# A change to a kernel

A Trainium2 kernel in raw Bass. Each change is traced through the code before it is run; then its result is given, and at the end why.

## The inputs

From the reference program:

~~~python
D_MODEL = 1024
BATCH = 1
SEQ = 1024
DEPTH = 1
DEC_BATCH = 8
DEC_SEQ = 1
PAST_LEN = 4096
PAGE_SIZE = 128
N_GROUPS = 4
W_GRP = D_MODEL // N_GROUPS
HEAD_DIM = 64
H_A = W_GRP // HEAD_DIM
H_C = W_GRP // HEAD_DIM
H_M = 4
HEAD_DIM_M = W_GRP // H_M
G_B = 4
GB_DIM = W_GRP // G_B
CHUNK = 128
QBLK = 128
C_PAIRS = ((128, 1), (512, 4), (2048, 16))
C_WIN = 2048
N_MEM = 256
N_BUCKETS = 32
MAX_DIST = 2048
CONV_W = 3
D_FF = ((8 * D_MODEL // 3 + 127) // 128) * 128
FORGET_BIAS_MEAN = 2.0
EPS = 1e-6
NEG = -1e30
PROJ_WIDTHS = (W_GRP, W_GRP, W_GRP, H_A, W_GRP, W_GRP, W_GRP, W_GRP, W_GRP, W_GRP)
D_IN = sum(PROJ_WIDTHS)
kernel_name = 'hybrid_fox_sgu_dilated_mem_decoder_step'
_drawn_inputs = setup_inputs
def setup_inputs(seed: int = 0) -> dict:
    key = jax.random.key(seed)
    ks = iter(jax.random.split(key, 40))
    def nrm(shape, scale=1.0):
        return scale * jax.random.normal(next(ks), shape, jnp.float32)
    n_pages = PAST_LEN // PAGE_SIZE
    n_used = DEC_BATCH * n_pages
    n_pool = n_used + (n_used + 3) // 4
    cw = min(C_WIN, PAST_LEN)
    page_table = jax.random.permutation(next(ks), n_pool)[:n_used].reshape(DEC_BATCH, n_pages).astype(jnp.int32)
    return {
        'x_prompt': nrm((BATCH, SEQ, D_MODEL)),
        'x_sample': nrm((DEC_BATCH, DEC_SEQ, D_MODEL)),
        'mem_prompt': nrm((BATCH, N_MEM, D_MODEL)),
        'cache_a_k': nrm((DEPTH, n_pool, PAGE_SIZE, H_A, HEAD_DIM)),
        'cache_a_v': nrm((DEPTH, n_pool, PAGE_SIZE, H_A, HEAD_DIM)),
        'cache_a_logf': jax.nn.log_sigmoid(FORGET_BIAS_MEAN + nrm((DEPTH, n_pool, PAGE_SIZE, H_A))),
        'cache_c_k': nrm((DEPTH, DEC_BATCH, cw, H_C, HEAD_DIM)),
        'cache_c_v': nrm((DEPTH, DEC_BATCH, cw, H_C, HEAD_DIM)),
        'cache_mem_k': nrm((DEPTH, DEC_BATCH, N_MEM, H_M, HEAD_DIM_M)),
        'cache_mem_v': nrm((DEPTH, DEC_BATCH, N_MEM, H_M, HEAD_DIM_M)),
        'state_ffn_conv': nrm((DEPTH, DEC_BATCH, CONV_W - 1, 2 * D_FF)),
        'page_table': page_table,
        'norm_mix': 1.0 + nrm((DEPTH, D_MODEL), 0.02),
        'w_in': nrm((DEPTH, D_MODEL, D_IN), D_MODEL ** -0.5),
        'b_forget': FORGET_BIAS_MEAN + nrm((DEPTH, H_A), 0.5),
        'qk_gain': 1.0 + nrm((DEPTH, 6, HEAD_DIM), 0.02),
        'w_spatial': nrm((DEPTH, G_B, CHUNK, CHUNK), CHUNK ** -0.5),
        'b_spatial': 1.0 + nrm((DEPTH, G_B, CHUNK), 0.1),
        'rel_bias': nrm((N_BUCKETS, H_C), 0.1),
        'norm_mem': 1.0 + nrm((DEPTH, D_MODEL), 0.02),
        'w_mem_kv': nrm((DEPTH, D_MODEL, 2 * W_GRP), D_MODEL ** -0.5),
        'norm_out': 1.0 + nrm((DEPTH, D_MODEL), 0.02),
        'w_out': nrm((DEPTH, D_MODEL, D_MODEL), D_MODEL ** -0.5),
        'norm_ffn': 1.0 + nrm((DEPTH, D_MODEL), 0.02),
        'w_up': nrm((DEPTH, D_MODEL, 2 * D_FF), D_MODEL ** -0.5),
        'conv_w': nrm((DEPTH, CONV_W, 2 * D_FF), CONV_W ** -0.5),
        'conv_b': nrm((DEPTH, 2 * D_FF), 0.02),
        'w_down': nrm((DEPTH, D_FF, D_MODEL), D_FF ** -0.5),
    }
def setup_inputs(seed=0):
    import zlib
    import numpy as np
    out = dict(_drawn_inputs(seed))
    spreads = {}
    factors = {'norm_mix': 2.825,
     'norm_mem': 2.837,
     'norm_out': 3.573,
     'norm_ffn': 2.936,
     'conv_b': 5.106}
    for name, (base, spread) in spreads.items():
        noise = np.random.default_rng([zlib.crc32(name.encode()), seed]).standard_normal(out[name].shape)
        drawn = base * np.exp(spread * noise) if base else spread * noise
        out[name] = jnp.asarray(drawn.astype(out[name].dtype))
    for name, factor in factors.items():
        out[name] = (out[name] * factor).astype(out[name].dtype)
    return out
~~~

## The kernel

This version passes the check below. Parts that the changes do not touch are left out, as marked.

~~~python
import math
import numpy as np
import concourse.bass as bass
from concourse import mybir
from concourse.alu_op_type import AluOpType as ALU
from contextlib import ExitStack
P = 128
DM, SEQ, NSAMP, NMEM = 1024, 1024, 8, 256
COLS = NSAMP + SEQ
KC = DM // P
NT = SEQ // P
WG, HD, NH = 256, 64, 4
DFF = 2816
FT = DFF // P
# ... lines 15 to 21 left out
BLK = [(0, 512), (512, 260), (772, 512), (1284, 512), (1796, 512)]
# ... lines 23 to 72 left out
def build(nc, t):
# ... lines 74 to 78 left out
    with ctx:
# ... lines 80 to 187 left out
        XP = {0: 0, 3: 1, 4: 2, 1: 3, 5: 4, 6: 5, 2: 6, 7: 7}
# ... lines 189 to 209 left out
        upr.append(at("upr1", [P, 7, 512], f32, o6 - 14336)[0])
# ... lines 211 to 224 left out
        HK = FT // 2
# ... lines 226 to 231 left out
        w_a = [at(f"wa{k}", [P, 512], f32, wa_off[k])[0] for k in range(HK)]
        w_b = [at(f"wb{k}", [P, 512], f32, set1 + 2048 * k)[0] for k in range(HK)]
        bh, bl, wh, wl, wr = [], [], [], [], []
        for n, o5 in enumerate((set0, set0 + 8256, set0 + 16512, spare)):
            h_, o6 = at(f"bh{n}", [P, H2], f32r, o5)
            bh.append(h_)
            h_, o6 = at(f"bl{n}", [P, H2], f32r, o6)
            bl.append(h_)
            h_, o6 = at(f"wh{n}", [P, 512], f32r, o6)
            wh.append(h_)
            wr.append(at(f"wr{n}", [P, 512], f32, o6)[0])
            h_, o6 = at(f"wl{n}", [P, 512], f32r, o6)
            wl.append(h_)
        xq0, o6 = at("xq0", [P, 4, H2], f32, A1 + 2 * 4128)
        assert o6 == A2
        xq1, o6 = at("xq1", [P, 4, H2], f32, conv0)
        xq2, o6 = at("xq2", [P, 4, H2], f32, o6)
# ... lines 249 to 276 left out
        def S(name):
            if name not in sems:
                sems[name] = ctx.enter_context(nc.semaphore(name))
            return sems[name]
# ... lines 281 to 288 left out
        WID = [w for _, w in BLK] + [512]
# ... lines 290 to 307 left out
        TOK = [(t["mem"][0:P], P, 9), (t["mem"][P:2 * P], P, 10), (t["x_sample"], NSAMP, 0)] + \
# ... lines 309 to 325 left out
        def chunk_turns():
            turns = {u: [] for u in range(-1, NU)}
            for b in range(1, 5):
                for kc in range(KC):
                    turns[UI[(b - 1, kc if kc < 4 else 7)]].append(POS[b] * KC + kc)
# ... lines 331 to 342 left out
        for u_ in range(NU):
            acc_ += k_room[u_]
            while n_ < NKP and acc_ * NKP >= (n_ + 1) * sum(k_room.values()) * 0.999:
                K_AT[u_].append(n_)
# ... lines 347 to 349 left out
        K_ASK = {u: [n + 4 for n in K_AT.get(u - 1, ()) if n + 4 < NKP] for u in range(NU)}
# ... lines 351 to 355 left out
        def load_pages(sp, pool, seq, group, slot, pages=range(4), dst=ring, sem="ring_ld"):
# ... lines 357 to 361 left out
        def ck_rows(cache, c, b0):
            if c == 0:
                v = cache[0, b0:b0 + 4, 1920:2048]
            elif c == 1:
# ... lines 366 to 370 left out
        cm = [(DIL, c, b0) for b0 in (0, 4) for c in range(3)] + [(MEMG, c, b0) for b0 in (0, 4) for c in range(2)]
        NCM = len(cm)
        def cm_load(sp, dst, i, sem, key):
            g, c, b0 = cm[i]
            if g == DIL:
                src = ck_rows(t["cache_c_" + key], c, b0)
                n = CROWS[c]
            else:
                src = t["cache_mem_" + key][0, b0:b0 + 4, c * P:(c + 1) * P].rearrange("b r h e -> r b (h e)")
                n = P
            sp.dma_start(dst[0:n], src).then_inc(sem, 16)
        HEADS = [(ATT, hh) for hh in range(NH)] + [(MEMG, 0), (MEMG, 2)] + [(DIL, hh) for hh in range(NH)]
        PAIR = [0, 0, 1, 1, 2, 3, 4, 4, 5, 5]
        PAIR_GROUP = [ATT, ATT, MEMG, MEMG, DIL, DIL]
        STEPS = len(HEADS) * NT
        VCOL = [slice(0, HD + 1), slice(HD + 1, 2 * HD + 2)]
        DORD = [4, 5, 6, 7, 0, 1, 2, 3]
        S3_, S1_, S2_, S4_, A11_, A12_, A22_ = range(7)
        PROD = [("P1", 0)]
        for p in range(FT):
            PROD += [("P5", p), ("P6", p), ("P2", p), ("P7", p)] + ([("P1", p + 1)] if p + 1 < FT else []) \
                + [("P4", p), ("P3", p)]
        p_no = {x: n + 1 for n, x in enumerate(PROD)}
        NPROD = len(PROD)
        slotX, slotY, slotW, slotF = [0], [1], [2], [3]
        for p in range(FT):
            slotX.append(slotF[p]); slotY.append(slotW[p]); slotW.append(slotX[p]); slotF.append(slotY[p])
        PHASE = ["P1", "P2", "P6", "P7", "P4", "P5", "P3"]
        NSTEP = len(PHASE) * HK
        def step_of(phase, k):
            return PHASE.index(phase) * HK + k
        def col_half(c):
            return slice(0, H2) if c == 0 else slice(H2, COLS)
        def operand(st):
            ph, k = PHASE[st // HK], st % HK
            f = k if ph in ("P1", "P6", "P7", "P5") else HK + k
# ... lines 407 to 424 stand in the diff
            SUM_BEFORE[step_of("P5", k_) - 2].append(("T1", k_))
            SUM_BEFORE[step_of("P3", k_) - 1].append(("S4", k_))
        SUM_BEHIND[26].append(("x12", 0))
# ... lines 428 to 435 stand in the diff
        def xq(mi, ni):
            return scr_x2[4 * mi:4 * mi + 4, :, col_half(ni)].rearrange("d p c -> p d c")
        OUT_AT = {"P2": (xq0, 0, 0), "P6": (xq1, 0, 1), "P7": (xq2, 1, 1), "P4": (xq0, 1, 0), "P5": (xq2, 1, 1), "P3": (xq1, 0, 1)}
        XT = [7, 6, 5, 4, 3, 2, 1, 0, "S"]
        SX = {0: 0, 2: 1, 3: 2, 1: 3}
        qdil = oN[:, :, WG:2 * WG]
        OCOL = {ATT: 0, DIL: WG, MEMG: 3 * WG}
        ALTERNATE = [7, 0, 6, 1, 5, 2, 4, 3]
        ALTERNATE_0 = [6, 0, 7, 1, 5, 2, 4, 3]
        PREP_TWO = {0: "k0", 2: "k1", 4: "q1", 6: "q0"}
        PREP_MEM = {0: "k0", 2: "q0", 6: "q1"}
        def two(H):
            return HEADS[H][0] != MEMG
        def prep_piece(H, s):
            if H + 1 >= len(HEADS):
                return None
            return (PREP_TWO if two(H + 1) else PREP_MEM).get(s)
        def gcol(H, r0):
            return ssx[r0:r0 + HD, 11 + HEADS[H][0]:12 + HEADS[H][0]]
        def nblk(g):
            return qtile(g) + 1 if two(g // NT) else 4
        def qtile(g):
            H, s = divmod(g, NT)
            return s if not two(H) else ALTERNATE_0[s] if H == 0 else ALTERNATE[s] if H + 1 < len(HEADS) else NT - 1 - s
        big_to = [0]
        for g_ in range(STEPS):
            big_to.append(big_to[-1] + (nblk(g_) > 4))
        FIRST = {"k0": 4, "k1": 5, "q1": 6, "q0": 7}
        prep_list = [(H, p) for H in range(len(HEADS)) for p in ((PREP_TWO if two(H) else PREP_MEM).values() if H else FIRST)]
        PN = {k: i + 1 for i, k in enumerate(prep_list)}
        def pbank(H, piece):
            return FIRST[piece] if H == 0 else 7 if (H, piece) == (1, "k0") else 3
        NVA = NSAMP * PAGES // 4
        NV = NVA + NCM
        def vset(k):
            if k < NVA:
# ... lines 472 to 481 left out
        for k_ in range(32, NVA):
            v_step[k_] = max(v_step[k_], M0 + 6)
        V_AT = {}
        for k_, g_ in enumerate(v_step):
            V_AT.setdefault(g_, []).append(k_)
# ... lines 487 to 494 left out
        H2_ORDER = [f for k_ in range(HK) for f in ((k_, HK + k_) if k_ >= 4 else (HK + k_,))]
# ... lines 496 to 498 left out
        def wb_total(k):
            return 16 * len(range(k % 4, 3 + NT, 4)) + 16 * (k // 4 + 1)
# ... lines 501 to 503 left out
        for k_ in range(NV):
            if vset(k_)[2]:
                SET_END[v_step[k_]] = SET_END.get(v_step[k_], []) + [(vset(k_)[0], k_)]
# ... lines 507 to 513 left out
        def _(sp):
            sp.dma_start(prm_a[:, :], t["prm"][:, 0:PR["gain"][1]]).then_inc(S("prm_ld"), 16)
            def w_load(q):
                b, kc = divmod(q, KC)
                b -= 1
                src = t["w_in"][0, kc * P:(kc + 1) * P, BLK[b][0]:BLK[b][0] + WID[b]] if b >= 0 else \
# ... lines 520 to 522 left out
                sp.dma_start(wst[:, q % 4, 0:WID[b]], src).then_inc(S(f"stage_ld{q % 4}"), 16)
# ... lines 524 to 540 left out
            def tok_load(i):
                src, n, _ = TOK[i]
# ... lines 543 to 546 left out
                sp.dma_start(tok[i % 4][0:n], src).then_inc(S(f"tok_ld{i % 4}"), 16)
# ... lines 548 to 585 left out
            def v_load(hp):
# ... lines 587 to 589 left out
                src = (o_va, o_vc, o_mv)[grp][:, c:c + 2 * HD].rearrange("(t p) e -> p t e", p=P)
                sp.dma_start(vst[:, par, 0:nk, 1:1 + 2 * HD], src).then_inc(S(f"v_ld{par}"), 16)
# ... lines 592 to 599 left out
            def toe_load(dst, row, sem):
                r = row + 3 if row else 0
                src = scr_r[r:r + 1, 0:SEQ]
                sp.dma_start(dst, bass.AP(src.tensor, src.offset, [[1, P], [1, SEQ]])).then_inc(S(sem), 16)
# ... lines 604 to 759 left out
                x2_store(d)
                if d == KC - 1:
                    sp.wait_ge(S("mv_lo"), 12)
                    sums_load(1)
                    plain_load(1)
                if 4 <= d + 3 < KC:
                    sp.wait_ge(S("wo_split"), d + 2)
                    sp.dma_start(wost(d + 3)[:, :, :], t["w_outL"][DORD[d + 3]]).then_inc(S(f"wgt_ld{(d + 3) % 2}"), 16)
            sp.wait_ge(S("stat"), KC + 1)
            sp.dma_start(scr_rs[0:KC * P].rearrange("(p c) -> p c", p=P), rstd_bc[:, 0:KC]).then_inc(S("pre_ld"), 16)
            sp.dma_start(scr_rs[KC * P:COLS].rearrange("(p c) -> p c", c=1), rstd_bc[P - NSAMP:P, KC:KC + 1]).then_inc(S("pre_ld"), 16)
            sp.wait_ge(S("pre_ld"), 80)
            sp.dma_start(rstd_bc[:, :], bass.AP(scr_rs.tensor, scr_rs.offset, [[0, P], [1, COLS]])).then_inc(S("mid_ld"), 16)
            def act_store(p):
                sp.wait_ge(S("gated"), p + 1)
                if p:
                    sp.wait_ge(S("act_st"), 16 * p)
                sp.dma_start(scr_act[p], va[:, :]).then_inc(S("act_st"), 16)
            def act_load(f, full=False):
                sp.wait_ge(S("act_st"), 16 * (f + 1))
                if f >= 4:
                    sp.wait_ge(S(f"stage_ld{f % 4}"), act_total(f - 4))
                c = slice(0, COLS if full else H2)
                sp.dma_start(act_t[f][:, c], scr_act[f, :, c]).then_inc(S(f"stage_ld{f % 4}"), 16)
            def act_load2(f):
                i = H2_ORDER.index(f)
                if i >= 4:
                    sp.wait_ge(S(f"x_ld{i % 4}"), h2_total(i - 4))
                if i == 0:
                    sp.wait_ge(S("act_st"), 16 * (FT - 1))
                if f == FT - 1:
                    sp.wait_ge(S("act_st"), 16 * FT)
                sp.dma_start(act_t[f][:, col_half(1)], scr_act[f, :, col_half(1)]).then_inc(S(f"x_ld{i % 4}"), 16)
            def down_w(mi, f):
                return dnL[f, :, 512 * mi:512 * mi + 512]
            def wa_load(k):
# ... lines 796 to 805 stand in the diff
                n = RING_NO[st]
                sp.wait_ge(S("p_done"), NPROD + st - 3)
                sp.dma_start(wr[st % 4][:, :], down_w(mi, HK + k)).then_inc(S(f"ring_ld{n % 4}"), 16)
            def x_quarter(i, dst, mi, ni):
                if i:
                    sp.wait_ge(S("y_ld"), 16 * i)
                sp.dma_start(dst[:, :, :], xq(mi, ni)).then_inc(S("y_ld"), 16)
            def y_store(ph, j):
                buf, mi, ni = OUT_AT[ph]
                sp.wait_ge(S("x2_add"), KC + 4 * EVICT.index(ph) + j + 1)
                sp.dma_start(t["o_yT"][:, 4 * mi + j, col_half(ni)], buf[:, j, :]).then_inc(S("y_out"), 16)
            for c in range(FT):
                if c + 2 < FT:
                    sp.wait_ge(S("p_done"), p_no["P7", c])
                    sums_load(c + 2)
                if c == 1:
                    sp.wait_ge(S("x2_st"), 16 * KC)
                if c:
                    act_store(c - 1)
                if c + 2 < FT:
                    sp.wait_ge(S("p_done"), p_no["P4", c])
                    plain_load(c + 2)
                if c == FT - 2:
                    sp.wait_ge(S("p_done"), p_no["P1", FT - 1])
                    for f in range(4):
                        act_load(f, True)
                    sp.wait_ge(S("p_done"), p_no["P5", FT - 1])
                    for k in range(8):
                        wa_load(k)
            sp.wait_ge(S("p_done"), p_no["P2", FT - 1])
            for f in range(4, 8):
                act_load(f)
            sp.wait_ge(S("p_done"), p_no["P7", FT - 1])
            for f in range(8, 16):
                act_load(f)
            sp.wait_ge(S("p_done"), p_no["P3", FT - 1])
            for k in range(8, HK):
                wa_load(k)
            for f in range(16, 21):
                act_load(f)
            for f in H2_ORDER[0:7]:
                act_load2(f)
# ... lines 848 to 855 stand in the diff
            x_quarter(0, xq0, 0, 0)
            for st in range(HK, NSTEP):
                ph, k = PHASE[st // HK], st % HK
                if st in RING_NO:
                    ring_load(st)
                if ph == "P2":
                    if k == 1:
# ... lines 863 to 869 stand in the diff
                if st == step_of("P6", 6):
                    sp.wait_ge(S("y_out"), 16 * 4)
                    x_quarter(3, xq0, 1, 0)
                if st == step_of("P5", 0):
                    for j in range(4):
                        y_store("P4", j)
                if st == step_of("P3", 3):
                    for j in range(4):
                        y_store("P5", j)
            for j in range(3):
                y_store("P3", j)
            for ch in range(2):
                sp.wait_ge(S("x2_add"), KC + 24 + ch)
                c0 = H2 + ch * HC
                sp.dma_start(t["o_yT"][:, 3, c0:c0 + HC], xq1[:, 3, ch * HC:(ch + 1) * HC]).then_inc(S("y_out"), 16)
            sp.wait_ge(S("out"), 48)
            sp.wait_ge(S("y_out"), 16 * 17)
        class PassTargets:
            def __init__(self, eng):
                self.eng, self.cur = eng, {}
            def wait(self, name, c):
                if c > self.cur.get(name, 0):
                    self.cur[name] = c
                    self.eng.wait_ge(S(name), c)
        def zview(k):
            return ps[0:rows(k), bank[k], :]
        def wait_zo_free(e, k):
            n = prompt_no[k]
            if n >= 4:
                m = [x for x in prompt_no if prompt_no[x] == n - 4][0]
                if m[0] == 2:
                    e.wait_ge(S("ob_ready"), m[1] + 1)
                done = sum(n_out[x[0]] for x in prompt_no if prompt_no[x] % 4 == n % 4 and prompt_no[x] < n and x[0] != 2)
                if done:
                    e.wait_ge(S(f"zo_out{n % 4}"), 16 * done)
        SBANK = lambda a: ps[:, 2 * a:2 * a + 2, :].rearrange("p b c -> p (b c)")
# ... lines 906 to 919 left out
        def _(pe):
# ... lines 921 to 965 left out
            def prep(H, piece):
                hp, i = PAIR[H], int(piece[1])
                src = (qst if piece[0] == "q" else kst)[:, hp % 2]
                bank_ = pbank(H, piece)
                if hp == 0:
                    src = qst0 if piece[0] == "q" else kst0
# ... lines 972 to 974 left out
                elif H > 0:
                    T_.wait("p_lo", PN[(H, piece)] - 1)
                nb = 2 if piece == "k0" and not two(H) else 4
                for j in range(nb):
                    m = pe.transpose(ps[:, bank_, j * P:(j + 1) * P], src[:, 4 * i + j, :], ident)
# ... lines 980 to 1026 left out
            def side_by_side(group):
                b = group[0][0]
                for kc in range(KC):
# ... lines 1030 to 1032 left out
                    for k in group:
# ... lines 1034 to 1042 left out
                        elif kc == KC - 1:
# ... lines 1044 to 1051 left out
            for u, k in enumerate(units):
# ... lines 1053 to 1068 left out
                for kc in range(KC):
# ... lines 1070 to 1082 left out
                    elif kc == KC - 1:
# ... lines 1084 to 1154 left out
            def turn(x):
# ... lines 1156 to 1167 left out
                for j in range(KC):
                    src = oS[:, j // 2, (j % 2) * P:(j % 2 + 1) * P] if tt == "S" else oN[:, tt, j * P:(j + 1) * P]
                    m = pe.transpose(OBANK(x, r)[:, j // 4, j % 4, :], src, ident[0:r, 0:r])
                m.then_inc(S("ot_pe"), 1)
            for g in range(STEPS + 3):
# ... lines 1173 to 1182 left out
                mine = V_AT.get(g, ())
# ... lines 1184 to 1284 left out
            T3 = lambda i: (hhi[:, i, half2], hlo[:, i, half2])
            B22 = lambda i: (hhi[:, 4 + i, half1], hlo[:, 4 + i, half1])
            T4 = lambda i: (hhi[:, 4 + i, half2], hlo[:, 4 + i, half2])
            def p1(p):
                pe.wait_ge(S("st_lo"), 3 * p + 1)
# ... lines 1290 to 1293 left out
                seven("P1", p, slotX[p], A11_, B11, True, (7,) * 4 if p == 0 else None)
            p1(0)
            for p in range(FT):
                f0 = p == 0
                pe.wait_ge(S("st_lo"), 3 * p + 2)
                if p:
                    pe.wait_ge(S("c_sum"), 5 * (p - 1) + 1)
                seven("P5", p, slotY[p], S1_, T1, True, (8,) * 4 if f0 else None)
                pe.wait_ge(S("st_lo"), 3 * p + 3)
                pe.wait_ge(S("copied"), 3 * p + 1)
                seven("P6", p, slotX[p], S2_, V, False, (9, 10, 12, 13) if f0 else None)
# ... lines 1305 to 1308 left out
                seven("P2", p, slotW[p], A12_, B21, True, (14, 14, 14, 15) if f0 else None)
# ... lines 1310 to 1316 left out
                seven("P7", p, slotX[p], S3_, T3, False)
# ... lines 1318 to 1320 left out
                seven("P4", p, slotX[p], A22_, T4, False, (11, 16, 19, 21) if f0 else None)
                pe.wait_ge(S("c_sum"), 5 * p + 2)
                seven("P3", p, slotY[p], S4_, B22, False)
            bank_of = [slotF[FT - 1], slotW[FT - 1], slotX[FT - 1], slotY[FT - 1]]
            def bank_free(ph, j):
                if ph == "P1":
                    pe.wait_ge(S("c_sum"), 5 * (FT - 1) + (-1, 1, 3, 4)[j])
                    return
                if ph == "P2":
                    pe.wait_ge(S("copied"), 3 * FT + j + 1)
                    return
                pe.wait_ge(S("x2_add"), KC + 4 * (PHASE.index(ph) - 2) + j + 1)
            FRESH = ("P1", "P6", "P5")
            for st in range(NSTEP):
                ph, k = PHASE[st // HK], st % HK
                n = st % 4
                pe.wait_ge(S("mv_lo"), MV0 + st + 1)
                pe.wait_ge(S("st_lo"), ST0 + st + 1)
                fresh = ph in FRESH
                for j in range(4):
# ... lines 1341 to 1343 left out
                    for ch in range(2):
# ... lines 1345 to 1347 left out
                        m = pe.matmul(out, lo_, bh[n][:, cs], start=False, stop=(k == HK - 1), skip_group_check=not fresh)
                        if k == HK - 1 and (j < 3 and ch == 1 or j == 3 and ch == 0 and st == NSTEP - 1):
# ... lines 1350 to 1352 left out
        def _(act):
# ... lines 1354 to 1365 left out
            def tok_square(i):
                _, n, c = TOK[i]
                act.wait_ge(S(f"tok_ld{i % 4}"), 16 * (i // 4 + 1))
# ... lines 1369 to 1406 left out
            def evict(u, k):
# ... lines 1408 to 1418 left out
                if b in COPY or b == 2:
                    if tt != "S":
                        wait_zo_free(act, k)
                    elif b == 1:
# ... lines 1423 to 1459 left out
            for u, k in enumerate(units[0:NU - 1]):
                evict(u, k)
# ... lines 1462 to 1568 left out
            evict(NU - 1, units[NU - 1])
            for g in range(STEPS + 4):
                for n, k in SET_END.get(g - 1, ()):
# ... lines 1572 to 1629 left out
            def scale_x2(d):
# ... lines 1631 to 1633 left out
                src = x2[:, XP[kc], :]
                act.activation(hgl[:, 0:COLS] if d == KC - 1 else src, src, ACT.Copy, scale=gain[:, 3, kc:kc + 1])\
                    .then_inc(S("hg"), 1)
            def x_high(dst, src):
                act.activation(dst, src, ACT.Copy).then_inc(S("mv_hi"), 1)
# ... lines 1639 to 1693 left out
            def u2_copy(c):
                act.wait_ge(S("p_done"), p_no["P6", c])
# ... lines 1696 to 1698 left out
            def u3_copy(c):
                act.wait_ge(S("p_done"), p_no["P7", c])
                copy_out(ug[:, half2], slotX[c])
            act.wait_ge(S("p_done"), p_no["P1", 0])
# ... lines 1703 to 1722 left out
            act.wait_ge(S("ms_pe"), 1)
            act.activation(rstd_bc[:, 0:KC + 1], ps[:, 6, 0:KC + 1], ACT.Sqrt, scale=1.0 / DM, bias=epsc[:, 0:1]).then_inc(S("ms_cp"), 1)
            u3_copy(0)
            w_vec(1)
            def tails(u, ft):
                act.activation(u10[:, ft, 0:2].unsqueeze(1), u[:, COLS - 2:COLS].unsqueeze(1), ACT.Copy)
                act.activation(u10[:, ft, 2:10].unsqueeze(1), u[:, 0:NSAMP].unsqueeze(1), ACT.Copy)
            def affine(dst, u, ft):
                act.activation(dst[:, NSAMP:COLS], u[:, NSAMP:COLS], ACT.Identity, scale=conv[:, 2, ft:ft + 1],
                               bias=conv[:, 3, ft:ft + 1]).then_inc(S("aff"), 1)
            def affine_g(p):
                act.wait_ge(S("c_sum"), 5 * p + 3)
                if p:
                    act.wait_ge(S("gated"), p)
                tails(ug, FT + p)
                affine(vg, ug, FT + p)
            def affine_a(p):
                act.wait_ge(S("c_sum"), 5 * p + 5)
                if p:
                    act.wait_ge(S("act_st"), 16 * p)
                tails(ua, p)
                affine(va, ua, p)
            def silu(p):
                act.wait_ge(S("tap"), 6 * p + 4)
                act.activation(vg[:, :], vg[:, :], ACT.Silu).then_inc(S("silu"), 1)
            def b_hi(st):
                ph, k = PHASE[st // HK], st % HK
                if st < 3:
                    act.wait_ge(S("p_done"), p_no["P3", FT - 2])
                elif st > 3:
                    act.wait_ge(S("p_done"), NPROD + st - 3)
                if ph in ("P1", "P2"):
                    f = k + (HK if ph == "P2" else 0)
                    act.wait_ge(S(f"stage_ld{f % 4}"), act_total(f))
                elif ph != "P7" and ph != "P3":
                    act.wait_ge(S("s_vec"), VEC_NO[{"P6": "T2", "P4": "T4", "P5": "T1"}[ph], k])
# ... lines 1759 to 1767 stand in the diff
                    act.wait_ge(S("s_vec"), VEC_NO["S1", k])
                act.activation(wh[st % 4][:, :], weight(st), ACT.Copy).then_inc(S("st_hi"), 1)
            def p1_copy(j):
                act.wait_ge(S("pair_done"), j + 1) if j < 3 else act.wait_ge(S("p_done"), NPROD + HK)
                b0 = 2 * (slotF, slotW, slotX, slotY)[j][FT - 1]
                act.activation(u_p1[:, j, :].rearrange("p (b c) -> p b c", b=2), ps[:, b0:b0 + 2, 0:HC], ACT.Copy)\
                    .then_inc(S("copied"), 1)
            for c in range(FT):
                more = c + 1 < FT
                if c:
                    if more:
                        w_plain(c + 1)
                    else:
                        b_hi(0)
                    affine_a(c - 1)
                    if more:
                        w_sums(c + 1)
                    else:
                        b_hi(1)
                    u2_copy(c)
                    if more:
                        w_vec(c + 1)
                    else:
                        w_hi(0)
                        w_hi(1)
                    silu(c - 1)
                    if not more:
                        b_hi(2)
                        w_hi(2)
                    u3_copy(c)
                if more:
                    act.wait_ge(S("p_done"), p_no["P1", c + 1])
                    act.wait_ge(S("c_sum"), 5 * c + 1)
                    copy_out(p1c[:, :], slotX[c + 1])
                affine_g(c)
            b_hi(3)
            w_hi(3)
# ... lines 1805 to 1815 stand in the diff
            def link(ins):
                chain[0] += 1
                ins.then_inc(S("dve_chain"), 1)
                dve.wait_ge(S("dve_chain"), chain[0])
            dve.memset(ssx[:, :], 1.0).then_inc(S("dve_set"), 1)
            dve.memset(fa[:, :], 0.0).then_inc(S("dve_set"), 1)
            dve.memset(epsc[:, :], EPS).then_inc(S("dve_set"), 1)
            dve.memset(lmask[:, :], 1.0).then_inc(S("dve_set"), 1)
            dve.wait_ge(S("dve_set"), 4)
            dve.memset(lmask[:, ::PAGES], 0.0).then_inc(S("dve_set"), 1)
            def tables():
                for s in (0, 2, 4):
                    link(dve.tensor_scalar(gq[:, s, :], gq[:, s, :], QSCALE, None, ALU.mult))
                dve.wait_ge(S("tab_ld"), 48)
                for j in range(3):
                    w = min(512, NR - 512 * j)
                    dve.wait_ge(S("rt_pe"), (1, 2, 6)[j])
                    dve.tensor_tensor(rtab[:, 512 * j:512 * j + w], ps[0:NH, (4, 7, 5)[j], 0:w], rtab[:, 512 * j:512 * j + w],
                                      ALU.add).then_inc(S("rtab"), 1)
                for c in range(3):
                    n = CROWS[c]
                    m = dve.tensor_scalar(bsamp[0:n, c, :], ps[0:n, 5, 256 + NH * c:256 + NH * c + NH],
                                          cv("lm")[0:n, c:c + 1], None, ALU.add)
                m.then_inc(S("rtab"), 1)
            dve.wait_ge(S("prm_ld"), 16)
            def split_lo(q):
                dve.wait_ge(S("w_hi"), q + 1)
                w = WAT[q // KC]
                dve.tensor_tensor(wlo[:, wslot(q), 0:w], wst[:, q % 4, 0:w], whi[:, wslot(q), 0:w].bitcast(f32),
                                  ALU.subtract).then_inc(S("w_split"), 1)
            def x_lo(i):
                dve.wait_ge(S("x_hi"), i + 1)
                c, w, kc, g = xwhere(i)
                dve.scalar_tensor_tensor(out=hlo[:, kc, c], in0=xslot(i), scalar=gain[:, g, kc:kc + 1],
                                         in1=hhi[:, kc, c].bitcast(f32), op0=ALU.mult, op1=ALU.subtract)\
                    .then_inc(S("x_split"), 1)
# ... lines 1852 to 2386 left out
            def x_low(dst, src, hi_, high=None):
                lows[0] += 1
                dve.wait_ge(S("mv_hi"), high or lows[0])
                dve.tensor_tensor(dst, src, hi_.bitcast(f32), ALU.subtract).then_inc(S("mv_lo"), 1)
# ... lines 2391 to 2411 left out
            def w_low(p, n, a, b):
                dve.wait_ge(S("st_hi"), 3 * p + n)
                dve.wait_ge(S("s_vec"), 2 * p + 2)
                dve.tensor_tensor(upl[p % 2][:, a:b, :], upr[p % 2][:, a:b, :], uph[p % 2][:, a:b, :].bitcast(f32), ALU.subtract).then_inc(S("st_lo"), 1)
# ... lines 2416 to 2477 left out
            def c11(p):
                dve.wait_ge(S("p_done"), p_no["P2", p])
# ... lines 2480 to 2494 left out
            def c21(p):
                dve.wait_ge(S("p_done"), p_no["P4", p])
                dve.scalar_tensor_tensor(out=c2(ug[:, half1]), in0=slot2(slotX[p]), scalar=-1.0, in1=c2(rstd_bc[:, half1]),
                                         op0=ALU.mult, op1=ALU.mult).then_inc(S("c_sum"), 1)
            def c12(p):
                dve.wait_ge(S("p_done"), p_no["P3", p])
# ... lines 2501 to 2520 left out
                dve.tensor_tensor(bl[st % 4][:, :], operand(st), bh[st % 4][:, :].bitcast(f32), ALU.subtract).then_inc(S("mv_lo"), 1)
            def w_lo(st):
                ph, k = PHASE[st // HK], st % HK
                dve.wait_ge(S("st_hi"), ST0 + st + 1)
                dve.tensor_tensor(wl[st % 4][:, :], weight(st), wh[st % 4][:, :].bitcast(f32), ALU.subtract).then_inc(S("st_lo"), 1)
            def ring_landed(st):
                n = RING_NO[st]
                dve.wait_ge(S(f"ring_ld{n % 4}"), ring_total(n))
                return wr[st % 4][:, :]
            def made(name, k):
                dve.wait_ge(S("s_vec"), VEC_NO[name, k])
            def summed(out, a, b, op):
                dve.tensor_tensor(out, a, b, op).then_inc(S("s_vec"), 1)
            def down_sum(name, k):
                top1, top2 = act_t[k][:, col_half(0)], act_t[k][:, col_half(1)]
                bot1, bot2 = act_t[HK + k][:, col_half(0)], act_t[HK + k][:, col_half(1)]
                wa, wb = w_a[k][:, :], w_b[k][:, :]
                if name == "T3":
                    if k >= 4:
                        i = H2_ORDER.index(k)
                        dve.wait_ge(S(f"x_ld{i % 4}"), h2_total(i))
                    else:
                        dve.wait_ge(S(f"stage_ld{k % 4}"), act_total(k))
                    i = H2_ORDER.index(HK + k)
                    dve.wait_ge(S(f"x_ld{i % 4}"), h2_total(i))
                    summed(top2, bot2, top2, ALU.subtract)
                if name == "T2":
                    made("T3", k)
                    dve.wait_ge(S("mv_lo"), MV0 + step_of("P1", k) + 1)
                    summed(top1, top1, top2, ALU.add)
                if name == "T4":
                    made("T2", k)
                    dve.wait_ge(S("mv_lo"), MV0 + step_of("P2", k) + 1)
                    summed(bot1, bot1, top1, ALU.subtract)
                if name == "T1":
                    made("T4", k)
# ... lines 2557 to 2563 stand in the diff
                    made("S3", k)
                    raw = ring_landed(step_of("P6", k))
                    summed(raw, raw, wa, ALU.subtract)
                if name == "S1":
                    made("S3", k)
                    raw = ring_landed(step_of("P4", k))
                    summed(wb, wb, raw, ALU.add)
                if name == "S2b":
                    dve.wait_ge(S("st_lo"), ST0 + step_of("P7", k) + 1)
                    summed(wa, wr[step_of("P4", k) % 4][:, :], wa, ALU.subtract)
                if name == "S4":
                    made("S2b", k)
                    raw = ring_landed(step_of("P3", k))
                    summed(raw, raw, wa, ALU.subtract)
                if name in ("x12", "x22", "x21"):
                    i, buf = {"x12": (2, xq1), "x22": (3, xq2), "x21": (4, xq0)}[name]
                    dve.wait_ge(S("y_ld"), 16 * i)
                    dve.wait_ge(S("copied"), 3 * FT + 4)
                    summed(buf[:, :, :], buf[:, :, :], u_p1[:, :, :], ALU.add)
            def evict(ph, j):
                e = EVICT.index(ph)
                end = (PHASE.index(ph) + 1) * HK
                dve.wait_ge(S("pair_done"), 3 * (e + 1) + j + 1) if j < 3 else dve.wait_ge(S("p_done"), NPROD + end)
                buf = OUT_AT[ph][0]
                if j == 0:
                    if ph == "P2":
                        dve.wait_ge(S("y_ld"), 16)
                    elif ph != "P5" and ph != "P3":
                        made({"P6": "x12", "P7": "x22", "P4": "x21"}[ph], 0)
                b0 = 2 * (slotF, slotW, slotX, slotY)[j][FT - 1]
                if ph == "P3" and j == 3:
                    dve.wait_ge(S("pair_done"), 3 * 7 + 1)
                    for ch in range(2):
                        if ch == 1:
                            dve.wait_ge(S("p_done"), NPROD + end)
                        q = buf[:, j, ch * HC:(ch + 1) * HC]
                        dve.tensor_tensor(q, ps[:, b0 + ch, 0:HC], q, ALU.add).then_inc(S("x2_add"), 1)
                    return
                q = c2(buf[:, j, :])
                dve.tensor_tensor(q, ps[:, b0:b0 + 2, 0:HC], q, ALU.add).then_inc(S("x2_add"), 1)
# ... lines 2604 to 2619 left out
                    taps(c - 1, ug, vg, FT + c - 1, 1)
                if more:
                    w_low(c + 1, 1, A11_, A22_ + 1)
                else:
                    b_lo(0)
                if c:
                    taps(c - 1, ua, va, c - 1, 2)
                c11(c)
                if c:
                    gated(c - 1)
                else:
                    dve.wait_ge(S("ms_cp"), 1)
                    dve.reciprocal(rstd_bc[:, 0:KC + 1], rstd_bc[:, 0:KC + 1]).then_inc(S("stat"), 1)
                if more:
                    w_low(c + 1, 2, S3_, S1_ + 1)
                else:
                    b_lo(1)
                c22(c)
                if c:
                    c22_scale(c)
                if more:
                    w_low(c + 1, 3, S2_, S4_ + 1)
                else:
                    w_lo(0)
                    w_lo(1)
                    b_lo(2)
                    w_lo(2)
                if c == 0:
                    c22_scale(c)
                c21(c)
                sample_g(c)
            c12(FT - 1)
            sample_a(FT - 1)
            b_lo(3)
            w_lo(3)
            taps(FT - 1, ug, vg, 2 * FT - 1, 1)
# ... lines 2656 to 2673 stand in the diff
        def _(pool):
            pool.memset(nhalf[:, :], -0.5).then_inc(S("pool_chain"), 1)
            chain = [1]
            def inverse_rms(out, src, width, done, value):
                r = src.shape[0]
                n = src.shape[1]
                pool.tensor_scalar(out, src, 1.0 / width, EPS, ALU.mult, ALU.add).then_inc(S("pool_chain"), 1)
                chain[0] += 1
                pool.wait_ge(S("pool_chain"), chain[0])
                pool.tensor_tensor(out, out, nhalf[0:r, 0:n], ALU.pow).then_inc(S(done), 1)
            pool.wait_ge(S("ca_ld"), 48)
            for i in range(2):
                pool.indirect_dma_start(out=lfp[:, i, :], out_offset=None, in_=lfpool,
                                        in_offset=bass.IndirectOffsetOnAxis(ap=pidx[:, i:i + 1], axis=0))\
                    .then_inc(S("lfp_ld"), 16)
            pool.wait_ge(S("x_sq"), 2)
            inverse_rms(rsx[:, 9:11], ssx[:, 9:11], DM, "rs_row", 1)
            def v_load(k):
                if k >= 4:
                    pool.wait_ge(S("v_used"), k - 3)
                if k < NVA:
                    pool.indirect_dma_start(out=vring[:, k % 4].rearrange("p r c -> p (r c)"), out_offset=None, in_=vrows,
                                            in_offset=bass.IndirectOffsetOnAxis(ap=gtab[:, 0, k:k + 1], axis=0))\
                        .then_inc(S(f"vr_ld{k % 4}"), 16)
                else:
                    cm_load(pool, vring[:, k % 4], k - NVA, S(f"vr_ld{k % 4}"), "v")
            for u, k in enumerate(units):
                if k == (0, "S"):
                    pool.wait_ge(S("x_sq"), 6)
                    inverse_rms(rsx[:, 0:4], ssx[:, 0:4], DM, "rs_row", 2)
                if k == (0, 3):
                    pool.wait_ge(S("x_sq"), len(TOK))
                    inverse_rms(rsx[:, 4:9], ssx[:, 4:9], DM, "rs_row", 3)
                    pool.wait_ge(S("const_ld"), 48)
                    pool.affine_select(out=wsT[:, :, :], in_=wsT[:, :, :], compare_op=ALU.is_ge, fill=0.0, base=0,
                                       pattern=[[0, NH], [1, P]], channel_multiplier=-1).then_inc(S("ws_mask"), 2)
# ... lines 2710 to 2815 left out
~~~

## The check

Each version is built for the chip and then run in the instruction-level simulator with its race detector on. The run must end, and the outputs must be finite and agree with the reference within bounds. A version can fail by a data race, a semaphore race, a deadlock, NaN or inf, wrong values, a read of memory that it has not written, or a refusal by the build. The simulator fills memory that was never written with NaN and refuses most reads of bytes that still belong to an earlier tile.

## Change 1, to the kernel above

~~~diff
--- before.py
+++ after.py
@@ -407,18 +407,18 @@
             return act_t[f][:, col_half(1 if ph in ("P7", "P3") else 0)]
         def weight(st):
             ph, k = PHASE[st // HK], st % HK
-            return (w_a[k] if ph in ("P1", "P7") else w_b[k] if ph == "P5" else wr[st % 4])[:, :]
+            return (w_a[k] if ph in ("P1", "P7") else w_b[k] if ph in ("P2", "P5") else wr[st % 4])[:, :]
         RING_NO = {}
-        for ph_ in ("P1", "P2", "P6", "P4", "P3"):
+        for ph_ in ("P1", "P6", "P4", "P3"):
             for k_ in range(HK):
                 RING_NO[step_of(ph_, k_)] = len(RING_NO)
         SUM_BEFORE = {st: [] for st in range(NSTEP)}
         SUM_BETWEEN = {st: [] for st in range(NSTEP)}
         SUM_BEHIND = {st: [] for st in range(NSTEP)}
         for k_ in range(HK):
-            SUM_BEFORE[5 + k_ if k_ < 6 else 2 * k_ - 1].append(("T3", k_))
-            SUM_BEHIND[5 + k_ if k_ < 6 else 2 * k_ - 1].append(("T2", k_))
-            SUM_BEHIND[13 + k_].append(("S3", k_))
+            SUM_BEFORE[6 + k_ if k_ < 5 else 2 * k_ + 1].append(("T3", k_))
+            SUM_BEHIND[6 + k_ if k_ < 5 else 2 * k_ + 1].append(("T2", k_))
+            SUM_BEHIND[14 + k_].append(("S3", k_))
             SUM_BEFORE[step_of("P6", k_) - 1].append(("S2", k_))
             SUM_BEFORE[step_of("P7", k_)].append(("T4", k_))
             SUM_BETWEEN[step_of("P4", k_)] += [("S1", k_), ("S2b", k_)]
@@ -428,8 +428,10 @@
         SUM_BEHIND[34].append(("x22", 0))
         SUM_BEHIND[38].append(("x21", 0))
         VEC_NO = {}
+        EVICT_AT = {step_of(ph_, HK - 1) + 2: ph_ for ph_ in PHASE[1:-1]}
         for st_ in range(NSTEP):
-            for x_ in SUM_BEFORE[st_] + SUM_BETWEEN[st_] + SUM_BEHIND[st_]:
+            first_, second_ = (SUM_BETWEEN, SUM_BEFORE) if st_ in EVICT_AT else (SUM_BEFORE, SUM_BETWEEN)
+            for x_ in first_[st_] + second_[st_] + SUM_BEHIND[st_]:
                 VEC_NO[x_] = 2 * FT + len(VEC_NO) + 1
         MV0, ST0 = 21, 3 * FT
         EVICT = ["P2", "P6", "P7", "P4", "P5", "P3"]
@@ -796,10 +798,13 @@
                 if k >= 4:
                     sp.wait_ge(S(f"ring_ld{k % 4}"), ring_total(k - 4))
                 sp.dma_start(w_a[k][:, :], down_w(0, k)).then_inc(S(f"ring_ld{k % 4}"), 16)
-            def wb_load(k):
-                if k >= 4:
-                    sp.wait_ge(S(f"tok_ld{k % 4}"), wb_total(k - 4))
-                sp.dma_start(w_b[k][:, :], down_w(1, k)).then_inc(S(f"tok_ld{k % 4}"), 16)
+            def wb_load(n):
+                if n >= 4:
+                    sp.wait_ge(S(f"tok_ld{n % 4}"), wb_total(n - 4))
+                if n >= HK:
+                    sp.wait_ge(S("st_lo"), ST0 + step_of("P2", n - HK) + 1)
+                src = down_w(0, HK + n) if n < HK else down_w(1, n - HK)
+                sp.dma_start(w_b[n % HK][:, :], src).then_inc(S(f"tok_ld{n % 4}"), 16)
             def ring_load(st):
                 ph, k = PHASE[st // HK], st % HK
                 mi = 1 if ph in ("P6", "P4") else 0
@@ -848,8 +853,10 @@
             act_store(FT - 1)
             sp.wait_ge(S("aff"), 2 * FT)
             sp.dma_start(t["o_u10"], u10[:, :, :]).then_inc(S("out"), 16)
-            for f in H2_ORDER[7:-1]:
-                act_load2(f)
+            for k in range(HK):
+                wb_load(k)
+                if k < 10:
+                    act_load2(H2_ORDER[7 + k])
             sp.wait_ge(S("act_st"), 16 * FT)
             act_load(21)
             act_load2(21)
@@ -863,7 +870,7 @@
                         x_quarter(1, xq1, 0, 1)
                     if k == 3:
                         x_quarter(2, xq2, 1, 1)
-                    wb_load(k)
+                    wb_load(HK + k)
                 if st == step_of("P6", 3):
                     for j in range(4):
                         y_store("P2", j)
@@ -1759,9 +1766,11 @@
                 act.activation(bh[st % 4][:, :], operand(st), ACT.Copy).then_inc(S("mv_hi"), 1)
             def w_hi(st):
                 ph, k = PHASE[st // HK], st % HK
-                if ph in ("P1", "P2", "P4"):
+                if ph in ("P1", "P4"):
                     n = RING_NO[st]
                     act.wait_ge(S(f"ring_ld{n % 4}"), ring_total(n))
+                elif ph == "P2":
+                    act.wait_ge(S(f"tok_ld{k % 4}"), wb_total(k))
                 elif ph in ("P6", "P3"):
                     act.wait_ge(S("s_vec"), VEC_NO["S2" if ph == "P6" else "S4", k])
                 elif ph == "P5":
@@ -1805,11 +1814,14 @@
             affine_a(FT - 1)
             silu(FT - 1)
             for st in range(4, NSTEP):
+                if st == HK + 1:
+                    p1_copy(0)
+                    p1_copy(1)
                 b_hi(st)
+                if st == HK + 1:
+                    p1_copy(2)
+                    p1_copy(3)
                 w_hi(st)
-                if st == HK + 2:
-                    for j in range(4):
-                        p1_copy(j)
         @block.vector
         def _(dve):
             chain = [0]
@@ -2557,7 +2569,7 @@
                     dve.wait_ge(S("mv_lo"), MV0 + step_of("P6", k) + 1)
                     summed(top1, bot2, top1, ALU.subtract)
                 if name == "S3":
-                    dve.wait_ge(S(f"tok_ld{k % 4}"), wb_total(k))
+                    dve.wait_ge(S(f"tok_ld{(HK + k) % 4}"), wb_total(HK + k))
                     dve.wait_ge(S("st_lo"), ST0 + step_of("P1", k) + 1)
                     summed(wa, wa, wb, ALU.subtract)
                 if name == "S2":
@@ -2656,18 +2668,25 @@
             taps(FT - 1, ua, va, FT - 1, 2)
             gated(FT - 1)
             for st in range(4, NSTEP):
-                for name, k in SUM_BEFORE[st]:
-                    down_sum(name, k)
+                ph = EVICT_AT.get(st)
+                if ph:
+                    evict(ph, 0)
+                    evict(ph, 1)
+                else:
+                    for name, k in SUM_BEFORE[st]:
+                        down_sum(name, k)
                 b_lo(st)
+                if ph:
+                    evict(ph, 2)
+                    evict(ph, 3)
                 for name, k in SUM_BETWEEN[st]:
                     down_sum(name, k)
                 w_lo(st)
+                if ph:
+                    for name, k in SUM_BEFORE[st]:
+                        down_sum(name, k)
                 for name, k in SUM_BEHIND[st]:
                     down_sum(name, k)
-                ph = PHASE[(st - 3) // HK]
-                if (st - 3) % HK == HK - 1 and ph in EVICT:
-                    for j in range(4):
-                        evict(ph, j)
             for j in range(4):
                 evict("P3", j)
         @block.gpsimd
~~~

### Trace

1. The diff, hunk by hunk.
 - `weight`: P2 weights move from `wr[st % 4]` to `w_b[k]`. `RING_NO` loses P2, so P6 becomes n=11..21, P4 22..32, P3 33..43.
 - Sum tables: T3 and T2 move to steps 6+k (k<5) or 2k+1, and S3 moves to 14+k.
 - `EVICT_AT` and `VEC_NO`: at evict steps the numbering takes BETWEEN before BEFORE.
 - `wb_load(n)`: n runs 0..21 on lanes `tok_ld{n%4}`. For n>=11 there is a new wait on `st_lo`.
 - SP: `wb_load(0..10)` is interleaved with `act_load2`, ahead of `act_load(21)`.
 - SP loop: `wb_load(k)` becomes `wb_load(HK + k)` in the P2 steps.
 - `w_hi`: P2 waits `tok_ld`.
 - ACT: the `p1_copy` calls move from step 13 to step 12.
 - S3: waits `wb_total(HK+k)`.
 - DVE loop: evictions move from the end of step 24 (and its like) into step 23 (and its like), with SUM_BEFORE after `w_lo` there.

2. Step numbers. HK=11 and NSTEP=77: P1 0..10, P2 11..21, P6 22..32, P7 33..43, P4 44..54, P5 55..65, P3 66..76. ST0=66, and `w_lo(st)` raises `st_lo` to ST0+st+1.

3. Does VEC_NO agree with DVE issue order? EVICT_AT is {23, 34, 45, 56, 67}. At 23, SUM_BEFORE holds S2 k=2; at 34, T4 k=1; at 45, only BETWEEN entries; at 56, T1 k=3; at 67, S4 k=2. DVE issues BETWEEN, `w_lo`, BEFORE, BEHIND there, and the numbering uses `(SUM_BETWEEN, SUM_BEFORE)`. They agree. Elsewhere the order is BEFORE, BETWEEN, BEHIND in both places.

4. Does `w_lo` spoil a raw weight? In the allocation, `wr.append(at(..., o6)[0])` does not advance o6, so `wl[n]` has the same bytes as `wr[n]`. At step 45, S1 and S2b read `wr` in BETWEEN, ahead of `w_lo`. At step 23, the late S2 touches slot 24%4=0 while `w_lo(23)` writes slot 3. No overlap.

5. Ring lanes with the new numbers. P6 k=0 is n=11, lane 3, whose predecessor is wa load 7. `ring_load(22)` waits `p_done` >= NPROD+19, so PE steps 0..18 are finished and that load was consumed. Slot `wr[2]` last served step 18 as `wl`, also finished. The body of `ring_total` is left out.

6. First round of w_b. `wb_load(0..10)` writes `set1 + 2048*k`, after SP has waited `p_done` for `p_no["P3", FT - 1]` and, in `act_store(FT-1)`, `gated` 22. PE is through with the last up product. Other tenants of those bytes are in lines left out. H2_ORDER has 18 entries; the old `[7:-1]` is indices 7..16 and the new `7 + k`, k=0..9, gives the same ten.

7. ACT `p1_copy` at step 12: copy 3 waits `p_done` NPROD+11, which is PE step 10, fed by `w_hi(10)` and `w_lo(10)`, already issued. PE step 11 waits `copied`, which these copies supply before ACT needs PE step 11. `b_hi(12)` needs only NPROD+9. No cycle arises here.

8. Second round of w_b on SP, first trip. At st=11, k=0, `wb_load(11)` waits `st_lo` >= ST0+12, raised by `w_lo(11)`. DVE reaches it after SUM_BEFORE[11] = T3 k=5, whose inputs are `act_t` 5 and 16 (H2 indices 6 and 7), issued earlier on SP. S3 k=0 in BEHIND[14] then waits load 11. Progress. At k=1 `x_quarter(1, xq1, ...)` follows that wait, so DVE and ACT are well past the conv work.

9. Middle trip. At st=16, k=5, `wb_load(16)` waits ST0+17. DVE step 16 has no BEFORE entry (T3 sits at 15 and 17), so `w_lo(16)` comes. S3 k=5 at BEHIND[19] needs load 16. Progress.

10. Last trip. At st=21, k=10, `wb_load(21)` runs `sp.wait_ge(S("st_lo"), ST0 + step_of("P2", n - HK) + 1)` with n-HK=10: ST0+22. Only `w_lo(21)` supplies the 22nd. What must DVE pass to reach `w_lo(21)`? Step 21 is not in EVICT_AT, so it first runs SUM_BEFORE[21]: T3 k=10 (2*10+1=21) and, from `SUM_BEFORE[step_of("P6", k_) - 1].append(("S2", k_))` with k=0, ("S2", 0).

11. What does S2 k=0 wait for? `made("S3", k)`: S3 k=0 was at step 14, satisfied. Then `raw = ring_landed(step_of("P6", k))`, which waits `ring_ld3` for ring load n=11. That load is `ring_load(22)`, called from `if st in RING_NO: ring_load(st)` in SP's iteration st=22. Could another line issue it earlier? The printed SP code before the loop has only `wa_load` 0..10 on these lanes in the down phase, and P2 steps are no longer in RING_NO.

12. Is SP's order fixed? Iteration 22 comes after iteration 21 on the one SP queue, and a wait holds the issuing sequencer; the Trainium skill's DMA page puts any semaphore wait there before dispatch. So `ring_load(22)` cannot be issued until `st_lo` is ST0+22.

13. The circle: SP at `wb_load(21)` waits `w_lo(21)`; DVE waits at S2 k=0, before `b_lo(21)` and `w_lo(21)`, for `ring_load(22)`, which lies behind `wb_load(21)` on SP. The old `wb_load(k)` had no `st_lo` wait, and `ring_load(22)` needed only PE step 18, which needs no DVE step 21. Hence the old order had no circle.

14. Could ACT or PE break it? ACT `w_hi(21)` only needs `tok_ld` of load 10, and it increments `st_hi`, not `st_lo`. PE finishes step 20 and waits `mv_lo` MV0+22. Neither raises `st_lo` or `ring_ld3`. The circle stands on every schedule.

15. Later places, briefly: eviction at step 23 waits for PE step 21, fed by DVE steps up to 21, so it adds no circle. S4 at 65 and later S2 entries have no SP wait on `st_lo` ahead of their ring loads.

16. Weighing: no earlier fault is visible in the printed lines. The SP/DVE circle at step 21 is certain, met after P2 has nearly finished. Forecast: the kernel stops there, with SP on `st_lo` and DVE on `ring_ld3`, a deadlock.

Verdict before the run: it deadlocks (chance of passing: 3 in 100).

### Result

The version deadlocked.

~~~text
DeadlockException: Deadlock detected!
simulate(): machine quiescent with 7 timeline(s) still parked — deadlock:
  Core 0: DVE waits for SP, SP waits for DVE.
  Core 0: DVE is stuck at I-20199 (TensorTensor, kernel.py:2545): ring_ld3 (Sem137) is 1088 and must be >= 1104. SP I-3546 (DMACopy, kernel.py:813) would add 16, but comes 1 instruction after I-3544, where SP is stuck; 8 more instructions would add to it.
  Core 0: SP is stuck at I-3544 (DMACopy, kernel.py:807): st_lo (Sem186) is 87 and must be >= 88. DVE I-20206 (TensorTensor, kernel.py:2537) would add 1, but comes 4 instructions after I-20199, where DVE is stuck; 55 more instructions would add to it.
  Core 0: PL is stuck at I-21294 (EventSemaphore, just after kernel.py:2776): barrier_Pool_Activation_PE_DVE_SP_gather (Sem96) is 0 and must be >= 4. ACT I-21285 (Drain, just after kernel.py:1778) would add 1, but comes 142 instructions after I-16867, where ACT is stuck; 3 more instructions would add to it.
  Core 0: ACT is stuck at I-16867 (Activation, kernel.py:1778): s_vec (Sem248) is 71 and must be >= 72. DVE I-20199 (TensorTensor, kernel.py:2545) would add 1, but DVE is stuck at it; 74 more instructions would add to it.
  Core 0: PE is stuck at I-12182 (EventSemaphore, just before kernel.py:1353): mv_lo (Sem179) is 42 and must be >= 43. DVE I-20204 (TensorTensor, kernel.py:2533) would add 1, but comes 3 instructions after I-20199, where DVE is stuck; 55 more instructions would add to it.
~~~

## Trying a fix

Step 13 found it: SP's `st_lo` 87 against 88 is `wb_load(21)`, DVE's `ring_ld3` 1088 against 1104 is S2 k=0. A repair can issue `ring_load(22)` ahead of that wait; trailing the reloads by one step keeps their guard.

~~~diff
--- before.py
+++ after.py
@@ -866,4 +866,6 @@
                 if st in RING_NO:
                     ring_load(st)
+                if HK < st <= 2 * HK:
+                    wb_load(st - 1)
                 if ph == "P2":
                     if k == 1:
@@ -871,5 +873,4 @@
                     if k == 3:
                         x_quarter(2, xq2, 1, 1)
-                    wb_load(HK + k)
                 if st == step_of("P6", 3):
                     for j in range(4):
~~~

Loads 11 to 21 now go out in iterations 12 to 22, the last behind `ring_load(22)`, which needs only PE step 18. S3 k=10 stands at step 24, late enough. `x_quarter(1, xq1, 0, 1)` still follows the first `st_lo` wait. The risk is a fault hidden after step 21, among the moved evictions or tenants in left-out lines; the printed counts agree, so passing is likely. Chance of passing: 85 in 100.

The patched version passed the check.

The pass confirms that issuing `ring_load(22)` ahead of `wb_load(21)` opens the circle, and no second fault shows behind step 21; the patched version was not run on a chip. The patch cures the fault and keeps the change and its `st_lo` guard. The Python loop only lays out SP's stream, and the P2 iterations issue nothing but these reloads and the two `x_quarter` loads. Moving loads 11 to 20 to the next iteration therefore leaves their order on SP as it was, and the one difference in the stream is that `ring_load(22)` now stands ahead of `wb_load(21)`.

## Why change 1 failed

An in-order queue may not wait for progress that itself needs a load standing later on that queue. The rule comes from the code's streams, and the Trainium skill's DMA page places a DMA's semaphore wait on the issuing sequencer before dispatch. The earlier kernel ran S2 equally early, but its `wb_load` had no `st_lo` wait, since w_b was not shared with P2 weights. A chip would hang on the same unsatisfiable waits; not run.

The trace in hindsight. The forecast was right, and steps 10 to 13 decided it. Step 10 names T3 k=10 ahead of S2 k=0; the append loop puts S2 k=0 first in SUM_BEFORE[21], which gives 44 + 27 + 1 = 72, the `s_vec` value printed, and leaves the circle unchanged. Step 15 says that the later S2 entries and S4 have no SP wait on `st_lo` ahead of their ring loads; the wait of `wb_load(21)` does stand ahead of them, but it needs only `w_lo(21)`, which DVE issues before those entries, so it closes no circle with them. The result shows that no unseen line issued that ring load earlier. Step 5 leaned on the unseen `ring_total`, and step 6 left other tenants of the w_b bytes open; the run of the patched version raises no fault there.

To carry over. When a buffer reuse adds a wait to a load on an in-order DMA-issuing queue, list what the awaited engine must pass before its increment, and check that none of it needs a load issued later on that same queue, above all at the last trip, where the next phase's early sums begin.
